# A change to a kernel

A Trainium2 kernel in Tile. Each change is traced through the code before it is run; then its result is given, and at the end why.

## The inputs

From the reference program:

~~~python
D_MODEL = 1024
BATCH = 1
SEQ = 256
DEPTH = 2
HEAD_DIM = 64
MIX_WIDTH = D_MODEL
MOBA_HEADS = 6
MLSTM_HEADS = 4
SWA_Q_HEADS = 6
SWA_KV_HEADS = 2
MOBA_WIDTH = MOBA_HEADS * HEAD_DIM
MLSTM_WIDTH = MLSTM_HEADS * HEAD_DIM
SWA_Q_WIDTH = SWA_Q_HEADS * HEAD_DIM
SWA_KV_WIDTH = SWA_KV_HEADS * HEAD_DIM
MOBA_BLOCK = 256
MOBA_TOPK = 3
MOBA_Q_CHUNK = 64
MLSTM_CHUNK = 64
CONV_WIDTH = 4
SWA_WINDOW = 128
ROPE_THETA = 10000.0
D_FF = 4 * D_MODEL
NORM_EPS = 1e-6
IN_SPLITS = (MOBA_WIDTH, MOBA_WIDTH, MOBA_WIDTH, SWA_Q_WIDTH, SWA_KV_WIDTH, SWA_KV_WIDTH, 2 * MLSTM_WIDTH, MLSTM_WIDTH, MLSTM_WIDTH, MLSTM_HEADS, MLSTM_HEADS)
IN_WIDTH = sum(IN_SPLITS)
GRID_W = 64
CTX_LEN = 256
N_Q_HEADS = 8
N_KV_HEADS = 2
GQA_GROUP = N_Q_HEADS // N_KV_HEADS
ATTN_WIDTH = N_Q_HEADS * HEAD_DIM
KV_WIDTH = N_KV_HEADS * HEAD_DIM
CONV_GROUPS = 4
CONV_WIDTH_2 = CONV_GROUPS * 64
CONV_K = 3
FOURIER_GROUPS = 4
FOURIER_GROUP_DIM = 64
N_BRANCHES = 3
D_FF_2 = 4 * D_MODEL
Q_BLOCK = 128
def setup_inputs(seed=0):
    out = dict(first_inputs(seed))
    for name, value in second_inputs(seed + 1).items():
        if name != "x":
            out[name + "_2"] = value
    return out
def setup_inputs(seed=0):
    import zlib
    import numpy as np
    out = dict(_drawn_inputs(seed))
    spreads = {}
    factors = {'conv_b': 4.109,
     'igate_b': 41.654,
     'mlstm_norm': 4.577,
     'moba_q_norm': 8.0,
     'moba_k_norm': 8.0,
     'swa_q_norm': 8.0,
     'swa_k_norm': 8.0,
     'swa_sinks': 3.645,
     'ctx_2': 8.0,
     'c_ctx_2': 3.045,
     'b_mod_2': 4.688,
     'g_norm1_2': 4.441,
     'g_norm2_2': 3.526,
     'g_q_2': 8.0,
     'g_k_2': 8.0}
    for name, (base, spread) in spreads.items():
        noise = np.random.default_rng([zlib.crc32(name.encode()), seed]).standard_normal(out[name].shape)
        drawn = base * np.exp(spread * noise) if base else spread * noise
        out[name] = __import__('jax').numpy.asarray(drawn.astype(out[name].dtype))
    for name, factor in factors.items():
        out[name] = (out[name] * factor).astype(out[name].dtype)
    return out
~~~

## The kernel

This version passes the check below. Parts that the changes do not touch are left out, as marked.

~~~python
import math
from contextlib import ExitStack
import numpy as np
import concourse.bass as bass
import concourse.tile as tile
from concourse import mybir
from concourse.masks import make_identity
F32 = mybir.dt.float32
F32R = mybir.dt.float32r
BF16 = mybir.dt.bfloat16
I32 = mybir.dt.int32
AF = mybir.ActivationFunctionType
ALU = mybir.AluOpType
AX = mybir.AxisListType
PSUM = bass.MemoryType.PSUM
P = 128
D = 1024
KC = D // P
S = 256
DEPTH = 2
# ... lines 21 to 23 left out
UNIT = 1024
# ... lines 25 to 31 left out
def _const_table():
    f = np.float32
    parts, off = [], {}
# ... lines 35 to 60 left out
    row = np.repeat((np.arange(4, dtype=f)[:, None] * inv2).astype(f), 64, axis=0)
# ... lines 62 to 87 left out
def _small_inputs(inp):
# ... lines 89 to 106 left out
    rows, roff = [], {}
# ... lines 108 to 142 left out
class Build:
# ... lines 144 to 148 left out
        self.tiny = None
        self.woff = 0
        self.HB = None
# ... lines 152 to 162 left out
    def t(self, pool, shape, tag, dt=F32, bufs=None):
        if pool is self.tiny:
            tag = self.chain + tag
        kw = {} if bufs is None else {"bufs": bufs}
        return pool.tile(shape, dt, tag=tag, name=self.nm(tag), **kw)
# ... lines 168 to 188 left out
    def row(self, name, n):
        o = self.roff[name] - self.rbase
        return self.R[:, o:o + n]
# ... lines 192 to 194 left out
    def unit(self, key, l, k0, kn, cols):
# ... lines 196 to 199 left out
        cn = len(cols)
# ... lines 201 to 205 left out
        hi = self.t(pool, [P, UNIT], "whi", F32R, bufs=b)
        lo = self.t(pool, [P, UNIT], "wlo", F32R, bufs=b)
# ... lines 208 to 211 left out
        src = self.wflat[at:at + P * n].rearrange("(p n) -> p n", p=P)
# ... lines 213 to 221 left out
    def mm3(self, out, sh, sl, mh, ml, start, stop):
        mm = self.nc.tensor.matmul
        mm(out, sh, mh, start=start, stop=False)
        mm(out, sh, ml, start=False, stop=False)
        mm(out, sl, mh, start=False, stop=stop)
    def dense_T(self, out, units, mov, first=True, last=True):
        pairs = [(h[:, k, :], lo[:, k, :]) for h, lo in units for k in range(h.shape[1])]
        assert len(pairs) == len(mov)
        for i, ((wh, wl), (mh, ml)) in enumerate(zip(pairs, mov)):
            self.mm3(out, wh, wl, mh, ml, first and i == 0, last and i == len(mov) - 1)
# ... lines 232 to 234 left out
        for i, ((wh, wl), (sh, sl)) in enumerate(zip(pairs, stat)):
            self.mm3(out, sh, sl, wh, wl, i == 0, i == len(stat) - 1)
    def units_M(self, key, l, cols, kk):
        us, k0 = [], 0
# ... lines 239 to 243 left out
    def mmt(self, cols=512):
        return self.t(self.ps_mm, [P, 512], "mm")
    def split(self, hi, lo, src):
        self.nc.scalar.activation(hi, src, AF.Copy)
        self.nc.vector.tensor_sub(lo, src, hi.bitcast(F32))
# ... lines 249 to 254 left out
    def wk(self, dt=F32):
        pool, width, bufs = self.work
        return self.t(pool, [P, width], "wk", dt, bufs=bufs)
    def sumsq(self, c, parts, st):
        nc = self.nc
        q = slice(st * S, (st + 1) * S)
        tag = "acc" if c == 0 else ("sql" if c == KC - 1 else "sq")
        sq = self.t(self.gp, [P, S], tag, bufs=1 if tag == "sq" else 2)
        nc.scalar.activation(sq, self.X[c][:, q], AF.Square)
        if tag == "sq":
            nc.gpsimd.tensor_tensor(parts[0], parts[0], sq, ALU.add)
        else:
            parts.append(sq)
    def rstd(self, parts):
        nc = self.nc
        ps = self.t(self.ps_qt, [P, 2], "qt")
        for tb in range(2):
            for i, p in enumerate(parts):
                nc.tensor.matmul(ps[:, tb:tb + 1], p[:, tb * P:(tb + 1) * P], self.ones[:, 0:1],
                                 start=i == 0, stop=i == len(parts) - 1)
        v = self.t(self.tiny, [P, 2], "nv")
        nc.vector.tensor_scalar(v, ps, 1.0 / D, EPS, ALU.mult, ALU.add)
        rc = self.t(self.gp, [P, 2], "rcol", bufs=3)
        self.rpow = nc.gpsimd.tensor_tensor(rc, v, self.mhalf[:, 0:2], ALU.pow)
        pr = self.t(self.ps_qt, [P, S], "qt")
        for tb in range(2):
            nc.tensor.transpose(pr[:, tb * P:(tb + 1) * P], rc[:, tb:tb + 1].to_broadcast([P, P]), self.cst("ident"))
        return rc, pr
    def mod_setup(self, pool):
        nc = self.nc
        self.pm = pool
# ... lines 286 to 297 left out
    def mod_step_(self, l, j):
        nc = self.nc
        w = self.t(self.pm, [P, D], "modw", bufs=2)
        nc.sync.dma_start(w, self.wmod[l, j])
        for i in range(2):
            if i == 1 and l == 1 and j >= 16:
                continue
            junk = self.t(self.pm, [P, D], "modjunk", BF16, bufs=1)
            nc.vector.scalar_tensor_tensor(junk, w, 1.0, self.crow[i], ALU.mult, ALU.mult,
                                           accum_out=self.modc[l][i][:, j:j + 1])
        if j < 47:
            return
        for i in range(2):
            n_ = 16 if (i == 1 and l == 1) else 48
            m = self.modc[l][i]
            nc.vector.tensor_tensor(m[:, :n_], m[:, :n_], self.cols(f"bm_{l}", 0, n_), ALU.add)
            g = self.modg[l][i]
# ... lines 315 to 317 left out
                nc.vector.tensor_scalar(g[:, 16:24], m[:, 16:24], 0.5, None, ALU.mult)
    def rope_tab(self, gain, l, cc, ss):
        nc = self.nc
        ta = self.t(self.ph, [P, 2, 64], f"ra_{gain}", bufs=1)
        tb = self.t(self.ph, [P, 2, 64], f"rb_{gain}", bufs=1)
        g = self.row(f"{gain}_{l}", 64)
        gs = self.row(f"{gain}_s_{l}", 64)
        for dst, tab, r in ((ta, cc, g), (tb, ss, gs)):
# ... lines 326 to 332 stand in the diff
        nc.scalar.activation(sq[:, :W], ps, AF.Square)
        s = self.t(self.tiny, [P, 16], "qs")
        nc.vector.tensor_reduce(s[:, :H], sq[:, :W].rearrange("p (h d) -> p h d", h=H), AX.X, ALU.add)
        v = self.t(self.tiny, [P, 16], "rs_v")
        nc.vector.tensor_scalar(v[:, :H], s[:, :H], 1.0 / (64 * gscale * gscale) if r2 is None else r2, EPS / (gscale * gscale), ALU.mult, ALU.add)
        y = self.rsqrt(v[:, :H], H)
        if r is not None:
            y2 = self.t(self.tiny, [P, 16], "qs")
            nc.vector.tensor_scalar(y2[:, :H], y, r, None, ALU.mult)
            y = y2[:, :H]
        qn = self.wk()
        p3 = ps.rearrange("p (h d) -> p h d", h=H)
        q3 = qn[:, :W].rearrange("p (h d) -> p h d", h=H)
# ... lines 346 to 352 stand in the diff
        nc.gpsimd.tensor_tensor(o3, q3, ta[:, tb, None, :].to_broadcast([P, H, 64]), ALU.mult)
        t2 = self.wk()
# ... lines 355 to 363 stand in the diff
            ps = self.t(self.ps_qt, [P, 2, 2, P], "qt")
            for c in range(cn):
# ... lines 366 to 398 stand in the diff
        sme = self.t(self.tiny, [P, 2], "sme")
        for tb in range(2):
            nc.scalar.activation(pp[:, tb, :], ps[:, tb, :], AF.Exp, bias=nmx[:, tb:tb + 1], accum_out=sme[:, tb:tb + 1])
        ri = self.t(self.tiny, [P, 2], "ri")
        nc.vector.reciprocal(ri, sme)
        for tb in range(2):
            nc.scalar.activation(pp[:, tb, :], pp[:, tb, :], AF.Copy, scale=ri[:, tb:tb + 1])
        pt = self.t(self.ps_tp, [P, 2, 256], "tp")
        for kb in range(2):
            for tb in range(2):
                nc.tensor.transpose(pt[:, kb, tb * P:(tb + 1) * P], pp[:, tb, kb * P:(kb + 1) * P], self.cst("ident"))
        th = self.t(self.pt, [P, 2, 256], "pth", F32R, bufs=self.TB)
        tl = self.t(self.pt, [P, 2, 256], "ptl", F32R, bufs=self.TB)
        self.split(th, tl, pt)
        self.pv([v[j][:, vb + kb, :] for kb in range(2)], th, tl, j, yhi, ylo)
    def pv(self, v, th, tl, j, yhi, ylo):
        nc = self.nc
        py = self.t(self.ps_py, [P, 512], "py")[:, 0:S]
# ... lines 417 to 420 left out
        rows = slice(64 * j, 64 * j + 64)
        other = slice(64 - 64 * j, 128 - 64 * j)
        t = self.t(self.gp, [P, S], "nt", bufs=2)[rows, :]
        nc.scalar.activation(t, py[other, :], AF.Copy)
        nc.vector.tensor_tensor(t, py[rows, :], t, ALU.add)
        self.split(yhi[rows, :], ylo[rows, :], t)
    def attnA(self, q, Z, v, vc, j, yhi, ylo, mask, sink=None, pool=None):
        nc = self.nc
        blk = (slice(0, P), slice(P, 3 * P))
        ps = self.t(self.ps_sc, [P, 512], "sc")
# ... lines 431 to 435 left out
        for tb in range(2):
# ... lines 437 to 441 left out
        sme = self.t(self.tiny, [P, 2], "sme")
        for tb in range(2):
            nc.scalar.activation(pp[:, blk[tb]], pp[:, blk[tb]], AF.Exp, bias=nmx[:, tb:tb + 1], accum_out=sme[:, tb:tb + 1])
        if sink is not None:
            es = self.t(self.tiny, [P, 2], "es")
            nc.scalar.activation(es, nmx, AF.Exp, bias=sink)
            nc.vector.tensor_tensor(sme, sme, es, ALU.add)
        ri = self.t(self.tiny, [P, 2], "ri")
        nc.vector.reciprocal(ri, sme)
        for tb in range(2):
            nc.vector.tensor_scalar(pp[:, blk[tb]], pp[:, blk[tb]], ri[:, tb:tb + 1], None, ALU.mult)
        yield
        pt = self.t(self.ps_tp, [P, 512], "tp")
        for i in range(3):
            nc.tensor.transpose(pt[:, i * P:(i + 1) * P], pp[:, i * P:(i + 1) * P], self.cst("ident"))
        th = self.t(self.pt, [P, 384], "pth", bufs=self.TB)
        nc.scalar.activation(th, pt[:, 0:384], AF.Copy)
        yield
        py = self.t(pool or self.ps_py, [P, 512], "qt" if pool else "py")
        nc.tensor.matmul(py[:, 0:S], v[:, 0, vc:vc + P], th[:, 0:S], start=True, stop=False)
# ... lines 462 to 468 stand in the diff
        tl = self.t(self.pt, [P, 4, 256], "ptl", F32R, bufs=self.TB)
# ... lines 470 to 476 stand in the diff
            sme = self.t(self.tiny, [P, 2], "sme")
            nc.scalar.activation(pp, ps, AF.Exp, bias=nmx[:, 0:1], accum_out=sme[:, 0:1])
            ri = self.t(self.tiny, [P, 2], "ri")
            nc.vector.reciprocal(ri[:, 0:1], sme[:, 0:1])
            nc.scalar.activation(pp, pp, AF.Copy, scale=ri[:, 0:1])
            pt = self.t(self.ps_tp, [P, 4, P], "tp")
            for kb in range(4):
                nc.tensor.transpose(pt[:, kb, :], pp[:, kb * P:(kb + 1) * P], self.cst("ident"))
            self.split(th[:, :, ts_], tl[:, :, ts_], pt)
        self.pv([v[j][:, kb, :] for kb in range(4)], th, tl, j, yhi, ylo)
    def U(self):
        return (self.t(self.up, [P, 512], "uhi", F32R, bufs=8), self.t(self.up, [P, 512], "ulo", F32R, bufs=8))
    def Uc(self, n):
        us = [self.U() for _ in range(8 * n // 512)]
        per = 512 // n
        return [tuple(a[:, (c % per) * n:(c % per + 1) * n] for a in us[c // per]) for c in range(8)]
    def prepA(self, c, gname, l, acc):
        nc = self.nc
        self.sumsq(c, acc, 0)
        return self.splitA(c, gname, l)
    def splitA(self, c, gname, l):
        nc = self.nc
        hi = self.t(self.ph, [P, S], "hhi", F32R, bufs=8)
        lo = self.t(self.ph, [P, S], "hlo", F32R, bufs=8)
        g = self.col(f"{gname}_{l}", c)
# ... lines 502 to 504 left out
    def layerA(self, l, H, acc):
        nc = self.nc
        ident = self.cst("ident")
        stat = [[(h[:, tb * P:(tb + 1) * P], lo[:, tb * P:(tb + 1) * P]) for h, lo in H] for tb in range(2)]
        Y = [self.U() for _ in range(4)]
        ych = [(Y[c // 2][0][:, (c % 2) * S:(c % 2 + 1) * S], Y[c // 2][1][:, (c % 2) * S:(c % 2 + 1) * S]) for c in range(8)]
        def tokmajor(cols, kk):
            us = self.units_M("w_in", l, cols, kk)
# ... lines 513 to 518 left out
        def queries(cols, gain):
            nch = len(cols) // P
            qr = []
            for tb, ps in enumerate(tokmajor(cols, 2)):
                qr.append(self.qk_norm_rope(ps[:, :len(cols)], 2 * nch, tb, tabs[gain], r2q[:, tb:tb + 1], rc[:, tb:tb + 1], gscale=0.125))
            qt = [self.t(self.up, [P, 512], "ulo", bufs=8) for _ in range(2)]
            for c0 in range(0, nch, 2):
                cn = min(2, nch - c0)
# ... lines 527 to 538 left out
        def new_Z():
            z = self.t(self.up, [P, 512], "uhi", bufs=8)
            Z = [z[:, j * S:(j + 1) * S] for j in range(2)]
            nc.gpsimd.memset(Z[0][64:128, :], 0.0)
            nc.gpsimd.memset(Z[1][0:64, :], 0.0)
            return Z
        with self.tc.tile_pool(name=f"att{l}", bufs=1, reuse_waits="tile") as self.pt:
# ... lines 546 to 559 left out
            rc, pr = self.rstd(acc)
            rrow = self.t(self.ph, [P, S], "rrow", bufs=1)
            nc.scalar.activation(rrow, pr, AF.Copy)
            r2 = self.t(self.ph, [P, 2], "r2", bufs=2)
# ... lines 564 to 566 left out
            for i in range(4):
                ps = pq[i] if i < 2 else xqk(i)
                xp = self.t(self.pt, [P, S + 3], "xp", bufs=2)
# ... lines 570 to 579 left out
                else:
                    for j in range(2):
                        rows = slice(64 * j, 64 * j + 64)
# ... lines 583 to 638 left out
            with self.tc.issue_after(self.rpow.ins):
                tabs = {g: self.rope_tab(g, l, "cc", "ss") for g in ("moba_q_norm", "moba_k_norm", "swa_q_norm", "swa_k_norm")}
# ... lines 641 to 643 left out
            kr = []
# ... lines 645 to 678 left out
            for tb in range(2):
# ... lines 680 to 690 left out
                sq = self.s1()
# ... lines 692 to 699 left out
            for c in range(2):
# ... lines 701 to 704 left out
                yh, yl = ych[c]
# ... lines 706 to 712 left out
            kr = []
# ... lines 714 to 738 left out
            for c in range(3):
                for j in range(2):
                    hp = 2 * c + j
                    heads.append(self.attnA(qTs[c], Zs[j], sv, 0, j, *ych[5 + c], self.cst("mask_w"), sink[:, hp:hp + 1], self.ps_qt if j else None))
# ... lines 743 to 750 left out
        acc = []
        H = []
        for d in range(KC):
            if d < 6:
                po = pacc[d // 2][:, (d % 2) * S:(d % 2 + 1) * S]
            else:
                u = self.unit(wkey, l, 0, 8, np.arange(d * P, (d + 1) * P))
                po = self.mmt()[:, :S]
                self.dense_T(po, [u], ych)
            nc.vector.tensor_tensor(self.X[d][:, :S], self.X[d][:, :S], po, ALU.add)
            H.append(self.prepA(d, "ln2", l, acc))
        rc, pr = self.rstd(acc)
        rsq = self.t(self.ph, [P, S], "rsq", bufs=1)
        nc.scalar.activation(rsq, pr, AF.Square)
        self.mark(f"A{l}.mlp")
        if l == DEPTH - 1:
            self.hctx = ExitStack()
            self.hp = self.hctx.enter_context(self.tc.tile_pool(name="hB", bufs=1, side="right", reuse_waits="tile"))
        acc = []
        Hn = []
        with self.tc.tile_pool(name=f"modA{l}", bufs=1, reuse_waits="tile") as pm:
            self.work = (pm, 512, 6)
            jobs = [(0, j) for j in range(24 * l, 24 * l + 24)]
            for g in range(2):
                us = []
                for f in range(16):
                    u = self.unit("w_up", l, 0, 8, np.arange((g * 16 + f) * P, (g * 16 + f + 1) * P))
                    if f % 2 == 0:
                        ps = self.mmt()
                        U = self.U()
                    self.dense_T(ps[:, (f % 2) * S:(f % 2 + 1) * S], [u], H)
                    if f % 2 == 1:
                        self.relu2(U, ps)
                        for q in range(2):
                            us.append((U[0][:, q * S:(q + 1) * S], U[1][:, q * S:(q + 1) * S]))
                        if f == 3 and g == 0:
                            with self.tc.issue_after(self.anchor.ins):
                                self.mod_setup(pm)
                        if jobs and (g or f > 3):
                            self.mod_step(*jobs.pop(0))
                for d in range(KC):
                    w = [self.unit("w_down", l, g * 16 + 8 * q, 8, np.arange(d * P, (d + 1) * P)) for q in range(2)]
                    ps = self.mmt()
                    self.dense_T(ps[:, :S], w, us)
                    tmp = self.wk()
                    nc.vector.tensor_tensor(tmp[:, :S], ps[:, :S], rsq, ALU.mult)
                    self.anchor = nc.vector.tensor_tensor(self.X[d][:, :S], self.X[d][:, :S], tmp[:, :S], ALU.add)
                    if g == 1:
                        if l + 1 < DEPTH:
                            Hn.append(self.prepA(d, "ln1", l + 1, acc))
                        else:
                            self.sumsq(d, acc, 0)
                    for _ in range(2 if len(jobs) > 16 else 1):
                        if jobs:
                            self.mod_step(*jobs.pop(0))
                    if not jobs and l == DEPTH - 1 and not self.HB:
                        ctx_parts = []
# ... lines 808 to 844 stand in the diff
        last = l == DEPTH - 1
        self.load_rows(l, "b", "c")
# ... lines 847 to 854 stand in the diff
        tk = self.rope_tab("g_k_2", l, "cc2", "ss2")
        if last:
            self.PB, self.TB = 3, 2
        Y = self.Uc(N)
# ... lines 859 to 876 stand in the diff
            def queries(us, tbs):
# ... lines 878 to 887 stand in the diff
                for i in range(2):
                    def proj(off):
                        u = self.unit("w_in_2", l, 0, 8, np.arange(off + i * P, off + (i + 1) * P))
                        ps = self.mmt()
                        self.dense_T(ps[:, :N], [u], Hn)
                        return ps
                    ps = proj(B_C)
                    c = self.wk()
                    nc.scalar.activation(c[:, :N], ps[:, :N], AF.Copy)
                    ps = proj(B_X)
                    up = self.t(self.pt, [P, 2, S + 2], "upad", bufs=1)
# ... lines 899 to 902 left out
                    y = self.wk()
# ... lines 904 to 908 left out
                    self.split(Y[i][0][:, :N], Y[i][1][:, :N], y[:, :N])
            def fourier():
                self.mark(f"B{l}.four")
                dft = self.cst("dft").rearrange("p (b n) -> p b n", b=2)
                for s in streams:
                    for c in range(2):
# ... lines 915 to 917 left out
                        ab = self.wk()
                        nc.scalar.activation(ab, ps, AF.Copy)
# ... lines 920 to 922 left out
                        q = slice(s * S, (s + 1) * S)
                        self.split(Y[2 + c][0][:, q], Y[2 + c][1][:, q], p2[:, :S])
            kv_cols, f_cols, q_cols = np.arange(B_K, B_K + 256), np.arange(B_F, B_F + 256), _head_cols(B_Q, GQA_PERM)
            U_ = lambda cols, kk: self.units_M("w_in_2", l, cols, kk)
            if last:
                q = queries(U_(q_cols, 2), [0, 1])
                four(U_(f_cols, 4), [0, 1])
                u = U_(kv_cols, 4)
                kv(u, [0, 1])
                kv(u, [2, 3])
                conv()
# ... lines 934 to 940 stand in the diff
                    kv(u1, t)
                    four(u2, t)
                u = U_(q_cols, 2)
                for st, t in ((1, [2, 3]), (0, [0, 1])):
                    self.chain = "p"
                    q = queries(u, t)
# ... lines 947 to 953 stand in the diff
            macc = [self.t(self.pt, [P, N], f"macc{d}", bufs=1) for d in range(KC)]
            def gate(b, d):
                u = self.unit("w_in_2", l, 0, 8, np.arange(B_G + b * D + d * P, B_G + b * D + (d + 1) * P))
                ps = self.mmt()
                self.dense_T(ps[:, :N], [u], Hn)
                t = self.wk()
                nc.scalar.activation(t[:, :N], ps[:, :N], AF.Tanh, scale=0.5)
                return t
            def branch(b, t, w, d, y, dst):
                ps = self.mmt()
                self.dense_T(ps[:, :N], [(w[0][:, :, d * P:(d + 1) * P], w[1][:, :, d * P:(d + 1) * P])], y)
                nc.vector.scalar_tensor_tensor(dst, t[:, :N], 1.0, ps[:, :N], ALU.add, ALU.mult)
            for b, key in ((0, "w_conv_out_2"), (1, "w_four_out_2")):
                ys = [(Y[2 * b + c][0][:, :N], Y[2 * b + c][1][:, :N]) for c in range(2)]
                for d in range(KC):
# ... lines 969 to 973 left out
                    else:
                        tmp = self.wk()
# ... lines 976 to 978 left out
            ya = [(Y[4 + c][0][:, :N], Y[4 + c][1][:, :N]) for c in range(4)]
            for d in range(KC):
                if d % 2 == 0:
                    w = self.unit(("w_attn_out_2", arow), l, 0, 4, np.arange(d * P, (d + 2) * P))
                t = gate(2, d)
                tmp = self.wk()
                branch(2, t, w, d % 2, ya, tmp[:, :N])
                nc.gpsimd.tensor_tensor(macc[d], macc[d], tmp[:, :N], ALU.add)
            ms = self.Uc(N)
            for d in range(KC):
# ... lines 989 to 1005 stand in the diff
        per = 512 // N
        jobs = [] if last else [(1, j) for j in range(48)]
        pm = ExitStack()
        if jobs:
            mod_pool = pm.enter_context(self.tc.tile_pool(name="modB", bufs=1, reuse_waits="tile"))
        def mod():
            if jobs and g:
                self.mod_step(*jobs.pop(0))
        for g in range(ng):
            if g == 1 and jobs:
                with self.tc.issue_after(self.anchor.ins):
                    self.mod_setup(mod_pool)
            us = []
            f = 0
            while f < nf:
                head = 3 if g == 0 and f == 0 and not last else per
                uu = [self.unit("w_ff1_2", l, 0, 8, np.arange((g * nf + f + i) * P, (g * nf + f + i + 1) * P)) for i in range(head)]
                if head == 3:
                    pp = [self.mmt() for _ in range(3)]
                    for st in streams:
                        q = slice(st * S, (st + 1) * S)
                        for i in range(3):
                            self.dense_T(pp[i][:, q], [uu[i]], [(h[:, q], lo[:, q]) for h, lo in H])
                    for i in range(3):
# ... lines 1030 to 1035 stand in the diff
                    for i in range(per):
                        q = slice(i * N, (i + 1) * N)
                        self.dense_T(ps[:, q], [uu[i]], Hn)
                        us.append((U[0][:, q], U[1][:, q]))
                    self.relu2(U, ps)
# ... lines 1041 to 1047 stand in the diff
                for d in range(KC):
                    mod()
                    w = [self.unit("w_ff2_2", l, g * nf + 8 * q, 8, np.arange(d * P, (d + 1) * P)) for q in range(nf // 8)]
                    ps = self.mmt()
                    self.dense_T(ps[:, a:b], w, mov)
                    for st in ss:
                        q = slice(st * S, (st + 1) * S)
                        self.anchor = nc.vector.scalar_tensor_tensor(self.X[d][:, q], ps[:, q], self.modc[l][st][:, 40 + d:41 + d], self.X[d][:, q], ALU.mult, ALU.add)
                        if g == ng - 1:
                            if last:
# ... lines 1058 to 1067 stand in the diff
        for tb in tbs:
            ps = self.mmt()
# ... lines 1070 to 1084 stand in the diff
            self.gp = ctx.enter_context(tc.tile_pool(name="gp", bufs=1))
            self.tiny = ctx.enter_context(tc.tile_pool(name="tiny", bufs=3))
            self.up = ctx.enter_context(tc.tile_pool(name="up", bufs=8))
            self.ps_mm = ctx.enter_context(tc.tile_pool(name="ps_mm", bufs=3, space=PSUM))
            self.ps_sc = ctx.enter_context(tc.tile_pool(name="ps_sc", bufs=2, space=PSUM))
            self.ps_tp = ctx.enter_context(tc.tile_pool(name="ps_tp", bufs=1, space=PSUM))
            self.ps_py = ctx.enter_context(tc.tile_pool(name="ps_py", bufs=1, space=PSUM))
            self.ps_qt = ctx.enter_context(tc.tile_pool(name="ps_qt", bufs=1, space=PSUM))
            self.X = [self.t(self.gp, [P, 512], f"X{c}") for c in range(KC)]
            self.C = self.t(self.gp, [P, self.cols_d.shape[1]], "C")
            self.ident = self.t(self.gp, [P, P], "ident")
            make_identity(nc, self.ident)
            self.ones = self.t(self.gp, [P, 1], "ones")
            self.modc = [[self.t(self.gp, [P, 48], f"modc{l}{i}") for i in range(2)] for l in range(DEPTH)]
            self.modg = [[self.t(self.gp, [P, 24], f"modg{l}{i}") for i in range(2)] for l in range(DEPTH)]
            nc.vector.memset(self.ones, 1.0)
            self.mhalf = self.t(self.gp, [P, 16], "mhalf")
            nc.vector.memset(self.mhalf, -0.5)
            self.WR, self.WB = 3, 4
            self.wp = ctx.enter_context(tc.tile_pool(name="wp", bufs=1))
            for c in range(KC):
                nc.sync.dma_start(self.X[c][:, :S], self.xT[c])
# ... lines 1107 to 1111 left out
            with tc.tile_pool(name="phA", bufs=1, reuse_waits="tile") as self.ph:
# ... lines 1113 to 1115 left out
                acc = []
                H = []
                for c in range(KC):
                    H.append(self.splitA(c, "ln1", 0))
                    x, sq = self.X[c][:, :S], self.X[c][:, S:]
                    if c % 2 == 0:
                        nc.scalar.activation(sq, x, AF.Square)
                        acc.append(sq)
                    else:
                        nc.gpsimd.tensor_tensor(sq, x, x, ALU.mult)
                        nc.vector.tensor_tensor(acc[-1], acc[-1], sq, ALU.add)
                        if c % 4 == 3:
                            last = acc.pop()
                            nc.vector.tensor_tensor(acc[-1], acc[-1], last, ALU.add)
                for l in range(DEPTH):
                    H, acc = self.layerA(l, H, acc)
            with tc.tile_pool(name="phB", bufs=1, reuse_waits="tile") as self.ph:
                self.work = (self.ph, 512, 4)
                self.PB, self.TB = 2, 1
                self.load_consts(self.na, self.consts_d.shape[1])
                for l in range(DEPTH):
                    self.layerB(l, acc)
            self.hctx.close()
        assert self.woff == _W_TOTAL, (self.woff, _W_TOTAL)
def _pack(plan, inp):
    flat = np.empty((_W_TOTAL,), np.float32)
    for off, key, l, k0, kn, cols in plan:
        perm = None
        if isinstance(key, tuple):
            key, perm = key
        w = inp[key][l]
        w = w[k0 * P:(k0 + kn) * P] if perm is None else w[perm[k0 * P:(k0 + kn) * P]]
        w = w[:, cols[0]:cols[-1] + 1] if len(cols) == cols[-1] - cols[0] + 1 and np.all(np.diff(cols) == 1) else w[:, cols]
        cn = len(cols)
        flat[off:off + P * kn * cn].reshape(P, kn, cn)[:] = w.reshape(kn, P, cn).transpose(1, 0, 2)
    return flat
def build(inp):
# ... lines 1153 to 1155 left out
    cols, coff, rows, roff = _small_inputs(inp)
    arr = {
        "in_x": np.ascontiguousarray(inp["x"][0].T).reshape(KC, P, S),
        "in_ctx": np.ascontiguousarray(inp["ctx_2"][0].T).reshape(KC, P, S),
        "in_wmod": np.ascontiguousarray(inp["w_mod_2"].transpose(0, 2, 1)).reshape(DEPTH, 48, P, D),
        "in_cvec": np.stack([inp["c_2"][0], inp["c_ctx_2"]]),
        "in_cols": cols, "in_rows": rows, "in_consts": consts,
    }
    ap = {k: nc.dram_tensor(k, v.shape, F32, kind="ExternalInput").ap() for k, v in arr.items()}
    wflat = nc.dram_tensor("in_w", (_W_TOTAL,), F32, kind="ExternalInput").ap()
# ... lines 1166 to 1180 left out
~~~

## The check

Each version is built for the chip and then run in the instruction-level simulator with its race detector on. The run must end, and the outputs must be finite and agree with the reference within bounds. A version can fail by a data race, a semaphore race, a deadlock, NaN or inf, wrong values, a read of memory that it has not written, or a refusal by the build. The simulator fills memory that was never written with NaN and refuses most reads of bytes that still belong to an earlier tile. Tile gives a tile its slot at its first write; tiles of one tag take their slots in the order in which the code first writes them, while other ready work may be reordered; a deadlock over slots is found when the kernel is built. The race detector takes semaphore waits and drains, with what follows from them, as order. Queue order serves between TensorE's matmuls and transposes, except in the row-tile case below; on another engine it does not order a compute instruction's write after an earlier compute instruction's read, whatever the distance. It also counts as data races, when nothing orders them, two engines on one PSUM bank and 32-partition quadrant, reads included; two matmuls from different row tiles of one tiling mode into one bank and quadrant; and two Pool instructions in which different Q7 cores both read or both write the same 16 partitions, the cores being counted from each operand's start partition. A wait on an engine's compute instruction covers its earlier compute instructions. Most reads of SBUF or PSUM bytes last written under another tensor's name are refused, padding included.

## Change 1, to the kernel above

~~~diff
--- before.py
+++ after.py
@@ -326,7 +326,7 @@
             src = self.cst(tab).rearrange("p (b d) -> p b d", b=2)
             nc.gpsimd.tensor_tensor(dst, src, r[:, None, :].to_broadcast([P, 2, 64]), ALU.mult)
         return ta, tb
-    def qk_norm_rope(self, ps, H, tb, tabs, r2=None, r=None, gain=None, gscale=1.0):
+    def qk_norm_rope(self, ps, H, tb, tabs, r2=None, r=None, gain=None, gscale=1.0, twice=False):
         nc = self.nc
         W = H * 64
         sq = self.wk()
@@ -346,7 +346,13 @@
         nc.vector.tensor_tensor(q3, p3, y[:, :, None].to_broadcast([P, H, 64]), ALU.mult)
         t1 = self.wk()
         o3 = t1[:, :W].rearrange("p (h d) -> p h d", h=H)
+        if twice:
+            out = self.wk()
+            o4 = out[:, :2 * W].rearrange("p (h r d) -> p h r d", h=H, r=2)
         if tabs is None:
+            if twice:
+                nc.vector.tensor_tensor(o4, q3[:, :, None, :].to_broadcast([P, H, 2, 64]), gain[:, None, None, :].to_broadcast([P, H, 2, 64]), ALU.mult)
+                return out
             nc.vector.tensor_tensor(o3, q3, gain[:, None, :].to_broadcast([P, H, 64]), ALU.mult)
             return t1
         ta, tbb = tabs
@@ -355,9 +361,12 @@
         t3 = t2[:, :W].rearrange("p (h d) -> p h d", h=H)
         nc.gpsimd.tensor_tensor(t3[:, :, 0:32], q3[:, :, 32:64], tbb[:, tb, None, 0:32].to_broadcast([P, H, 32]), ALU.mult)
         nc.gpsimd.tensor_tensor(t3[:, :, 32:64], q3[:, :, 0:32], tbb[:, tb, None, 32:64].to_broadcast([P, H, 32]), ALU.mult)
+        if twice:
+            nc.vector.tensor_tensor(o4, o3[:, :, None, :].to_broadcast([P, H, 2, 64]), t3[:, :, None, :].to_broadcast([P, H, 2, 64]), ALU.add)
+            return out
         nc.vector.tensor_tensor(t1[:, :W], t1[:, :W], t2[:, :W], ALU.add)
         return t1
-    def q_to_T(self, qr, NCH, hi, lo):
+    def q_to_T(self, qr, NCH, Q):
         nc = self.nc
         for c0 in range(0, NCH, 2):
             cn = min(2, NCH - c0)
@@ -366,33 +375,19 @@
                 for tb in range(2):
                     nc.tensor.transpose(ps[:, c, tb, :], qr[tb][:, (c0 + c) * P:(c0 + c + 1) * P], self.cst("ident"))
             src = ps[:, 0:cn].rearrange("p c b t -> p c (b t)")
-            self.split(hi[:, c0:c0 + cn, :], lo[:, c0:c0 + cn, :], src)
-    def k_to_Z(self, ps, Z, c0, n):
-        for j in range(2):
-            rows = slice(64 * j, 64 * j + 64)
-            zh, zl = Z[j]
-            self.split(zh[rows, c0:c0 + n], zl[rows, c0:c0 + n], ps[rows, :n])
-    def new_Z(self, n, tag=None):
-        Z = []
-        u = None if tag else self.U()
-        for j in range(2):
-            if tag:
-                zh = self.t(self.pt, [P, n], f"{tag}h{j}", F32R, bufs=1)
-                zl = self.t(self.pt, [P, n], f"{tag}l{j}", F32R, bufs=1)
-            else:
-                zh, zl = u[0][:, j * n:(j + 1) * n], u[1][:, j * n:(j + 1) * n]
-            rows = slice(64 - 64 * j, 128 - 64 * j)
-            self.nc.gpsimd.memset(zh[rows, :].bitcast(F32), 0.0)
-            self.nc.gpsimd.memset(zl[rows, :].bitcast(F32), 0.0)
-            Z.append((zh, zl))
-        return Z
-    def attn256(self, qhi, qlo, Zj, zc, v, vb, j, yhi, ylo):
+            for j in range(2):
+                rows, other = slice(64 * j, 64 * j + 64), slice(64 - 64 * j, 128 - 64 * j)
+                hi = Q[j][rows, c0:c0 + cn, :]
+                nc.scalar.activation(hi, src[rows], AF.Copy)
+                nc.vector.tensor_sub(Q[j][other, c0:c0 + cn, :], src[rows], hi.bitcast(F32))
+    def attn256(self, q, Zj, zc, v, vb, j, yhi, ylo):
         nc = self.nc
         zh, zl = Zj
         ps = self.t(self.ps_sc, [P, 2, 256], "sc")
         for tb in range(2):
             ts_ = slice(tb * P, (tb + 1) * P)
-            self.mm3(ps[:, tb, :], qhi[:, ts_], qlo[:, ts_], zh[:, zc:zc + 256], zl[:, zc:zc + 256], True, True)
+            nc.tensor.matmul(ps[:, tb, :], q[:, ts_], zh[:, zc:zc + 256], start=True, stop=False)
+            nc.tensor.matmul(ps[:, tb, :], q[:, ts_], zl[:, zc:zc + 256], start=False, stop=True)
         nmx = self.t(self.tiny, [P, 2], "nmx")
         pp = self.t(self.pt, [P, 2, 256], "pp", bufs=self.PB)
         nc.vector.tensor_reduce(nmx, ps, AX.X, ALU.max, negate=True)
@@ -462,7 +457,7 @@
         nc.tensor.matmul(py[:, P:S], v[:, 1, vc:vc + P], th[:, S:S + P], start=False, stop=True)
         rows = slice(64 * j, 64 * j + 64)
         self.split(yhi[rows, :], ylo[rows, :], py[rows, 0:S])
-    def attn512(self, qhi, qlo, Zj, v, j, yhi, ylo):
+    def attn512(self, q, Zj, v, j, yhi, ylo):
         nc = self.nc
         zh, zl = Zj
         th = self.t(self.pt, [P, 4, 256], "pth", F32R, bufs=self.TB)
@@ -470,7 +465,8 @@
         for tb in range(2):
             ts_ = slice(tb * P, (tb + 1) * P)
             ps = self.t(self.ps_sc, [P, 512], "sc")
-            self.mm3(ps, qhi[:, ts_], qlo[:, ts_], zh, zl, True, True)
+            nc.tensor.matmul(ps, q[:, ts_], zh, start=True, stop=False)
+            nc.tensor.matmul(ps, q[:, ts_], zl, start=False, stop=True)
             nmx = self.t(self.tiny, [P, 2], "nmx")
             nc.vector.tensor_reduce(nmx[:, 0:1], ps, AX.X, ALU.max, negate=True)
             pp = self.t(self.pt, [P, 512], "pp", bufs=self.PB)
@@ -808,37 +804,46 @@
                         for c in range(KC):
                             self.sumsq(c, ctx_parts, 1)
                         self.HB = self.new_H()
-                        self.norm_mod(0, 0, 1, ctx_parts, self.HB)
+                        xg = [self.norm_pre(0, 0, 1, c, pm) for c in range(KC)]
+                        self.norm_mod(0, 0, 1, ctx_parts, xg, self.HB)
             assert not jobs
+            if l == DEPTH - 1:
+                xg = [self.norm_pre(0, 0, 0, c, pm) for c in range(KC)]
+                self.norm_mod(0, 0, 0, acc, xg, self.HB)
         return Hn, acc
     def split_scaled(self, hi, lo, src, r):
         self.nc.scalar.activation(hi, src, AF.Copy, scale=r)
         self.nc.vector.scalar_tensor_tensor(lo, src, r, hi.bitcast(F32), ALU.mult, ALU.subtract)
-    def relu2(self, U, ps, n=512):
-        nc = self.nc
+    def relu2(self, U, ps):
         rl = self.wk()
-        nc.scalar.activation(rl[:, :n], ps[:, :n], AF.Relu)
-        nc.scalar.activation(U[0][:, :n], rl[:, :n], AF.Square)
+        self.nc.scalar.activation(rl, ps, AF.Relu)
+        self.square(U, rl)
+    def square(self, U, rl):
+        nc = self.nc
+        nc.scalar.activation(U[0], rl, AF.Square)
         sq = self.wk()
-        nc.gpsimd.tensor_tensor(sq[:, :n], rl[:, :n], rl[:, :n], ALU.mult)
-        self.anchor = nc.vector.tensor_sub(U[1][:, :n], sq[:, :n], U[0][:, :n].bitcast(F32))
+        nc.gpsimd.tensor_tensor(sq, rl, rl, ALU.mult)
+        self.anchor = nc.vector.tensor_sub(U[1], sq, U[0].bitcast(F32))
     def new_H(self):
         return [(self.t(self.hp, [P, 512], "hhi", F32R, bufs=8), self.t(self.hp, [P, 512], "hlo", F32R, bufs=8))
                 for _ in range(KC)]
-    def norm_mod(self, l, which, st, parts, H):
+    def norm_pre(self, l, which, st, c, pool):
+        q = slice(st * S, (st + 1) * S)
+        xg = self.t(pool, [P, S], "xg", bufs=8)
+        g = self.modg[l][st][:, 8 * which + c:8 * which + c + 1]
+        self.nc.scalar.activation(xg, self.X[c][:, q], AF.Copy, scale=g)
+        return xg
+    def norm_mod(self, l, which, st, parts, xg, H):
         nc = self.nc
         _, pr = self.rstd(parts)
         q = slice(st * S, (st + 1) * S)
         for c in range(KC):
             t = self.t(self.gp, [P, S], "nt", bufs=2)
-            nc.vector.tensor_tensor(t, self.X[c][:, q], pr, ALU.mult)
-            g = self.modg[l][st][:, 8 * which + c:8 * which + c + 1]
+            hi, lo = H[c][0][:, q], H[c][1][:, q]
             sh = self.modc[l][st][:, 24 * which + c:24 * which + c + 1]
-            nc.vector.tensor_scalar(t, t, g, sh, ALU.mult, ALU.add)
-            hi, lo = H[c][0][:, q], H[c][1][:, q]
-            nc.scalar.activation(hi, t, AF.Copy)
-            eng = nc.gpsimd if c % 2 else nc.vector
-            eng.tensor_tensor(lo, t, hi.bitcast(F32), ALU.subtract)
+            nc.vector.tensor_tensor(t, xg[c], pr, ALU.mult)
+            nc.scalar.activation(hi, t, AF.Identity, bias=sh)
+            nc.vector.scalar_tensor_tensor(lo, t, sh, hi.bitcast(F32), ALU.add, ALU.subtract)
     def layerB(self, l, acc):
         nc = self.nc
         ident = self.cst("ident")
@@ -847,8 +852,6 @@
         streams = [0] if last else [0, 1]
         N = S * len(streams)
         H = self.HB
-        if l == 0:
-            self.norm_mod(0, 0, 0, acc, H)
         Hn = [(h[:, :N], lo[:, :N]) for h, lo in H]
         stat = [[(h[:, tb * P:(tb + 1) * P], lo[:, tb * P:(tb + 1) * P]) for h, lo in H] for tb in range(4)]
         tq = self.rope_tab("g_q_2", l, "cc2", "ss2")
@@ -859,18 +862,21 @@
         with self.tc.tile_pool(name=f"attB{l}", bufs=1, reuse_waits="tile") as self.pt:
             self.mark(f"B{l}.kv")
             self.chain = "p"
-            Z = self.new_Z(2 * S, "zb")
+            Z = [[self.t(self.pt, [P, 2 * S], f"z{p}{j}", F32R, bufs=1) for p in "hl"] for j in range(2)]
             v = [self.t(self.pt, [P, 4, P], f"v{j}", F32R, bufs=1) for j in range(2)]
             Fs = [self.t(self.pt, [P, 2, S], "Fs", bufs=len(streams)) for _ in streams]
             tbs = [0, 1] if last else [2, 3, 0, 1]
             def kv(us, tbs):
-                pk = self.t(self.ps_qt, [P, 2, P], "qt")
+                pk = self.t(self.ps_qt, [P, 2, 2, P], "qt")
                 for tb, ps in self.tokmajor2(us, stat, tbs):
                     for j in range(2):
                         self.split(v[j][:, tb, 64 * j:64 * j + 64], v[j][:, tb, 64 - 64 * j:128 - 64 * j], ps[:, P + 64 * j:P + 64 * j + 64])
-                    kr = self.qk_norm_rope(ps[:, :P], 2, tb, tk if tb < 2 else None, gain=self.row(f"g_k_2_{l}", 64))
-                    nc.tensor.transpose(pk[:, tb % 2, :], kr[:, :P], ident)
-                self.k_to_Z(pk.rearrange("p b t -> p (b t)"), Z, tbs[0] * P, S)
+                    kr = self.qk_norm_rope(ps[:, :P], 2, tb, tk if tb < 2 else None, gain=self.row(f"g_k_2_{l}", 64), twice=True)
+                    for j in range(2):
+                        nc.tensor.transpose(pk[:, j, tb % 2, :], kr[:, j * P:(j + 1) * P], ident)
+                ks = slice(tbs[0] * P, tbs[0] * P + S)
+                for j in range(2):
+                    self.split(Z[j][0][:, ks], Z[j][1][:, ks], pk[:, j].rearrange("p b t -> p (b t)"))
             def four(us, tbs):
                 for tb, ps in self.tokmajor2(us, stat, tbs):
                     nc.scalar.activation(Fs[tb // 2][:, tb % 2, :], ps[:, :S], AF.Copy)
@@ -878,10 +884,9 @@
                 qr = []
                 for tb, ps in self.tokmajor2(us, stat, tbs):
                     qr.append(self.qk_norm_rope(ps, 8, tb, tq if tb < 2 else None, gain=self.row(f"g_q_2_{l}", 64), gscale=0.125))
-                hi = self.t(self.pt, [P, 4, S], "qhi", F32R, bufs=1)
-                lo = self.t(self.pt, [P, 4, S], "qlo", F32R, bufs=1)
-                self.q_to_T(qr, 4, hi, lo)
-                return hi, lo
+                Q = [self.t(self.pt, [P, 4, S], f"q{j}", F32R, bufs=1) for j in range(2)]
+                self.q_to_T(qr, 4, Q)
+                return Q
             def conv():
                 self.chain = ""
                 self.mark(f"B{l}.conv")
@@ -934,7 +939,7 @@
                 fourier()
                 self.chain = "h"
                 self.mark(f"B{l}.heads")
-                self.attnB(0, *q, Z, v, Y)
+                self.attnB(0, q, Z, v, Y)
             else:
                 u1, u2 = U_(kv_cols, 4), U_(f_cols, 4)
                 for t in ([2, 3], [0, 1]):
@@ -947,7 +952,7 @@
                     if st == 1:
                         fourier()
                     self.chain = "h"
-                    self.attnB(st, *q, Z, v, Y)
+                    self.attnB(st, q, Z, v, Y)
                 conv()
             self.chain = ""
             self.mark(f"B{l}.gate")
@@ -989,17 +994,37 @@
                 self.split(*ms[d], macc[d])
         self.mark(f"B{l}.wo")
         H = self.new_H()
+        pool = ExitStack()
+        px = pool.enter_context(self.tc.tile_pool(name=f"xg{l}", bufs=1, reuse_waits="tile"))
+        if last:
+            for d in range(KC):
+                sh = self.modc[l][0][:, 24 + d:25 + d]
+                self.split(H[d][0][:, S:S + 2], H[d][1][:, S:S + 2], sh.to_broadcast([P, 2]))
         for st in streams:
             q = slice(st * S, (st + 1) * S)
-            parts = []
+            parts, xg = [], []
             for d in range(KC):
                 u = self.unit("w_o_2", l, 0, 8, np.arange(d * P, (d + 1) * P))
                 ps = self.mmt()
                 self.dense_T(ps[:, :S], [u], [(h[:, q], lo[:, q]) for h, lo in ms])
                 nc.vector.scalar_tensor_tensor(self.X[d][:, q], ps[:, :S], self.modg[l][st][:, 16 + d:17 + d], self.X[d][:, q], ALU.mult, ALU.add)
                 self.sumsq(d, parts, st)
-            self.norm_mod(l, 1, st, parts, H)
+                if not last:
+                    xg.append(self.norm_pre(l, 1, st, d, px))
+                else:
+                    g = self.modg[l][0][:, 8 + d:9 + d]
+                    nc.scalar.activation(H[d][0][:, :S], self.X[d][:, :S], AF.Copy, scale=g)
+                    nc.vector.scalar_tensor_tensor(H[d][1][:, :S], self.X[d][:, :S], g, H[d][0][:, :S].bitcast(F32), ALU.mult, ALU.subtract)
+            if last:
+                _, pr = self.rstd(parts)
+                rrow = self.t(self.gp, [P, S], "nt", bufs=2)
+                nc.scalar.activation(rrow, pr, AF.Copy)
+            else:
+                self.norm_mod(l, 1, st, parts, xg, H)
+        pool.close()
         Hn = [(h[:, :N], lo[:, :N]) for h, lo in H]
+        if last:
+            Hn = [(h[:, :S + 2], lo[:, :S + 2]) for h, lo in H]
         self.mark(f"B{l}.mlp")
         ng = 2 * len(streams)
         nf = 32 // ng
@@ -1030,6 +1055,20 @@
                         U = self.U()
                         us.append(U)
                         self.relu2(U, pp[i])
+                elif last:
+                    U = self.U()
+                    rl = self.wk()
+                    for i in range(2):
+                        q = slice(i * S, (i + 1) * S)
+                        ps = self.mmt()
+                        self.dense_T(ps[:, :S + 2], [uu[i]], Hn)
+                        t = self.wk()
+                        nc.vector.tensor_tensor(t[:, :S], ps[:, :S], rrow, ALU.mult)
+                        b = self.t(self.tiny, [P, 1], "sh")
+                        nc.vector.tensor_copy(b, ps[:, S:S + 1])
+                        nc.scalar.activation(rl[:, q], t[:, :S], AF.Relu, bias=b)
+                        us.append((U[0][:, q], U[1][:, q]))
+                    self.square(U, rl)
                 else:
                     ps = self.mmt()
                     U = self.U()
@@ -1041,7 +1080,9 @@
                 f += head
                 mod()
             passes = [[st] for st in streams] if g == ng - 1 else [streams]
-            acc = [[], []]
+            acc, xgs = [[], []], [[], []]
+            if g == ng - 1 and not last:
+                self.HB = self.new_H()
             for ss in passes:
                 a, b = ss[0] * S, (ss[-1] + 1) * S
                 mov = [(h[:, a:b], lo[:, a:b]) for h, lo in us]
@@ -1058,10 +1099,9 @@
                                 nc.sync.dma_start(self.out[d], self.X[d][:, :S])
                             else:
                                 self.sumsq(d, acc[st], st)
+                                xgs[st].append(self.norm_pre(l + 1, 0, st, d, mod_pool))
                 if g == ng - 1 and not last:
-                    if ss[0] == 0:
-                        self.HB = self.new_H()
-                    self.norm_mod(l + 1, 0, ss[0], acc[ss[0]], self.HB)
+                    self.norm_mod(l + 1, 0, ss[0], acc[ss[0]], xgs[ss[0]], self.HB)
         assert not jobs
         pm.close()
     def tokmajor2(self, us, stat, tbs):
@@ -1070,15 +1110,15 @@
             n = us[0][0].shape[2]
             self.dense_M(ps[:, :n], us, stat[tb])
             yield tb, ps[:, :n]
-    def attnB(self, s, hi, lo, Z, v, Y):
+    def attnB(self, s, Q, Z, v, Y):
         for c in range(4):
             for j in range(2):
                 yh, yl = Y[4 + c]
                 q = slice(s * S, (s + 1) * S)
                 if s == 0:
-                    self.attn512(hi[:, c, :], lo[:, c, :], Z[j], v, j, yh[:, q], yl[:, q])
+                    self.attn512(Q[j][:, c, :], Z[j], v, j, yh[:, q], yl[:, q])
                 else:
-                    self.attn256(hi[:, c, :], lo[:, c, :], Z[j], S, v, 2, j, yh[:, q], yl[:, q])
+                    self.attn256(Q[j][:, c, :], Z[j], S, v, 2, j, yh[:, q], yl[:, q])
     def run(self):
         tc, nc = self.tc, self.nc
         with ExitStack() as ctx:
~~~

### Trace

**Step 1. The diff by hunk.**
- `qk_norm_rope`: new `twice`, which writes `out` (tag `wk`) as [P, H, 2, 64].
- `q_to_T`: writes `Q[j]`, hi in rows `64j..`, lo in the other half. `k_to_Z` and `new_Z` go, with their memsets.
- `attn256`, `attn512`: two matmuls into the `sc` bank in place of `mm3`.
- End of `layerA`: `norm_pre` fills `xg` tiles (8 slots in `pm`), and stream 0's `norm_mod` moves here from `layerB`.
- `relu2` loses `n`; `square` is split out.
- `norm_mod`: takes `xg`, with bias in the activation.
- `layerB`: `Z` as four [P,512] tiles, `pk` as [P,2,2,P] in `qt`, `q0`/`q1` tiles.
- wo: pool `xg{l}`. In the last layer H holds g·X in 256 columns plus the shift in 2 columns, and `rrow` sits in tag `nt`.
- ff1, last layer: 258-column matmuls, tiny tag `sh`.
- End of the MLP: `new_H` moved before the passes, and `norm_pre(l + 1, 0, st, d, mod_pool)` inside the d loop.
- `attnB`: signature.

**Step 2. `twice`, slots and layout.** Tag `wk` has 4 slots in phase B. With tabs the first writes are sq, qn, t1, t2, out. The fifth takes sq's slot, which is free once `tensor_reduce` has read it. Without tabs t1 is never written and takes no slot. With H=2, `out[:, :256]` holds head 0 twice, then head 1 twice. The transpose of `kr[:, j * P:(j + 1) * P]` puts k_j in both 64-row halves of `pk[:, j, tb % 2, :]`. `pk` is 2·2·128·4 = 2048 bytes, exactly one bank.

**Step 3. Does the score keep its value?** `Q[j]` holds hi in its own half and lo in the other, and `zh`, `zl` hold k in both halves. The two matmuls sum hi·zh + lo·zh + hi·zl + lo·zl, which is the full product. No zero rows are needed, so the lost memsets matter only if some row of Z stays unwritten. `self.split(Z[j][0][:, ks], ...)` writes all 128 rows, and `ks` covers 0:256 and 256:512. `tensor_sub(Q[j][other...], src[rows], hi.bitcast(F32))` has one PSUM and one SBUF input, both starting at partition 64j. That is legal: the Trainium skill's PSUM page allows VectorE one tensor input from PSUM. `Q[j]` is written in both halves for all c0.

**Step 4. `layerA` end.** For the context stream, `norm_pre(0, 0, 1, c, pm)` runs under `not jobs`, after (0,47). Layer 1 pops (0,24..47), so `modg[0]` is final. The second group of 8 `xg` tiles reuses the slots released by the first `norm_mod`. The line `if l == DEPTH - 1:` stands inside the pool's `with`, after `assert not jobs`, and all eight `sumsq` calls on `acc` come before it. The SBUF total cannot be formed, since the constant and row sizes are left out; the growth is 8 KiB in this pool.

**Step 5. `norm_mod`.** t = g·X·rstd; hi = t + sh; lo = (t + sh) − hi. This matches the old algebra. `pr` is the only PSUM tensor input.

**Step 6. wo, layer 0.** `norm_pre(l, 1, st, d, px)` reads `modg[0][st][:, 8 + d]`, written in phase A. Stream 0 uses 8 slots, `norm_mod` reads them, and stream 1 follows. No slot cycle arises.

**Step 7. Last layer's MLP.** Do the 258 columns all have writers? Columns 0:256 come from the two g·X lines and 256:258 from the broadcast split, hi and lo both. The output takes 258·4 = 1032 bytes of a bank. Then relu(rrow·Wᵀ(gX) + Wᵀsh) equals relu(Wᵀh). The `wk` first writes are t, rl, t, sq: four slots. `rrow` keeps one of two `nt` slots with no later user. `per` = 2 matches `range(2)`.

**Step 8. Is the layer-1 gain ready when the new `norm_pre` reads it?** In `layerB` with l=0, `norm_pre(l + 1, 0, st, d, mod_pool)` reads `self.modg[1][st][:, d:d+1]`. Its producer is `mod_step_(1, j)`, where `if j < 47: return` precedes `g = self.modg[l][i]`. So the printed code reaches the gains only at j=47.

Run the counter. `jobs` holds (1,0)..(1,47), and `mod()` pops one only when `g` is nonzero. N=512, so ng=4, nf=8, per=1.
- g=0: no pops.
- g=1: 8 from the f loop, 8 from the d loop (`passes = [streams]`): j=0..15.
- g=2: the same: j=16..31.
- g=3, f loop: j=32..39.
- g=3, pass [0]: d=0 pops j=40, d=3 pops j=43, d=7 pops j=47.

`mod()` is the first statement of each d trip, so the trip that finalises the gains is d=7 of pass 0.

**Step 9. Follow the reads.** At g=3, pass [0], d=0, after job 40, the trip calls `self.sumsq(...)` and then `norm_pre(1, 0, 0, 0, mod_pool)`. Its activation takes `scale=g` from `modg[1][0][:, 0:1]`, seven trips before that tile's write. The same holds for d=1..6. Only d=7 of stream 0 and all of stream 1 come after the write.

The old code read the gains inside `norm_mod(l + 1, 0, ss[0], ...)` after all eight d trips, when job 47 had already been issued. The diff keeps that call last but moves the gain read forward.

**Step 10. Does something else write those bytes?** `modg` tiles are allocated once in `gp` under `modg{l}{i}`. The printed initialisation memsets only `ones` and `mhalf`. Phase A handles only `(0, j)` jobs, and `issue_after` adds order behind the anchor, not data. The bodies of `mod_setup` and of the `mod_step` wrapper are left out; each printed call to the wrapper passes one job. Dependencies follow code order, so the later write cannot be moved ahead of the read: it is a write after a read.

**Step 11. Remaining place.** `new_H` before the passes only makes handles. Their first writes are in `norm_mod` of pass 0, after the last ff1 read of H. It closes.

**Step 12. Weighing.** The attention rewrite, the shift columns and the early phase-A norm hold on the printed lines. The moved gain read is certain on every schedule: seven columns of `modg[1][0]` are read before any write to that tile. The simulator should stop on a read of memory never written, before NaN could reach an output. A refusal at build for a tile with no slot yet is the lesser alternative.

Verdict before the run: it reads memory that it has not written, or goes out of bounds (chance of passing: 4 in 100).

### Result

The version read memory that it had not written, or went out of bounds.

~~~text
RuntimeError: Attempt to read data for sbuf tensor modg10_18_100 (id: 23) accessed memory that's uninitialized
~~~

## Trying a fix

Steps 8 and 9 found it: `modg10_18_100` is `modg[1][0]`, which `norm_pre` reads from d=0 of pass 0, before job 47 writes it. Two pops per ff1 trip at g=3 take jobs 32 to 47 before the passes and leave the moved gain read in place.

~~~diff
--- before.py
+++ after.py
@@ -1080,4 +1080,6 @@
                 f += head
                 mod()
+                if g == ng - 1:
+                    mod()
             passes = [[st] for st in streams] if g == ng - 1 else [streams]
             acc, xgs = [[], []], [[], []]
~~~

With g=3 and eight f trips, sixteen pops reach job 47, so every `norm_pre` of both passes follows the gains' write. No tile or slot is added, and `assert not jobs` still holds; the d loops of g=3 find the list empty. The left-out `mod_step` wrapper is a small risk. A larger one is a fault later in layer 1 that this stop hid, in the two shift columns or the 258-column matmuls. Chance of passing: 84 in 100.

The patched version passed the check.

The pass confirms that finishing job 47 before the passes removes the stop; it was not run on a chip. The patch cures the fault: the gains are written before their first read. It gives up interleaving jobs 40 to 47 with pass 0's `w_ff2_2` trips. Calling `norm_pre` after the d loop, before `norm_mod`, should by the code's order also mend it, at the cost of the moved read; that was not run. No hunk was tested alone.

## Why change 1 failed

By the check's text, memory that was never written may as a rule not be read. Tile draws the order between accesses to one tile from the order of the code, so it cannot put a later write before an earlier read of the same bytes.

A chip would be harmed (not run): by the code's order the activation would scale X by leftover bytes, so `xg` and layer 1's input would be wrong. The Trainium skill's page "ScalarE: Activation LUTs" gives `func(scale * in + bias)`, which makes the gain a direct factor.

The trace in hindsight. Steps 8 and 9 decided it: the job counter run by hand, then the first moved read set against the finishing job. Step 10 rested on left-out bodies of `mod_setup` and the `mod_step` wrapper; the message settles that neither had written the bytes in question by the time of the read. Step 4 left the SBUF total open; the failing version got past the build, so space was no obstacle. The patched version keeps the attention rewrite and the shift columns of steps 2, 3 and 7 as the change wrote them, and it passes with them in place, though no run tested them alone.

To carry over. When a change moves a read of a computed value earlier in the code, find the statement that first writes those bytes and check that it still comes before the first moved read. Where a job queue produces the value, count the queue to the job that writes it.
